# A change to a kernel

A Trainium2 kernel in raw Bass. Each change is traced through the code before it is run; then its result is given, and at the end why.

## The inputs

From the reference program:

~~~python
D_MODEL = 1024
BATCH = 1
SEQ = 256
DEPTH = 2
GRID_W = 64
CTX_LEN = 256
HEAD_DIM = 64
NORM_EPS = 1e-6
POOL_WIDTH = D_MODEL // 4
POOL_WINDOWS = (2, 4, 8, 16)
POOL_GROUP = POOL_WIDTH // 4
GLA_WIDTH = D_MODEL // 4
GLA_DK = 64
GLA_DV = 64
GLA_HEADS = GLA_WIDTH // GLA_DV
GLA_GATE_RANK = 16
GLA_GATE_NORM = 16.0
GLA_CHUNK = 64
ATTN_WIDTH = D_MODEL // 2
ATTN_Q_HEADS = ATTN_WIDTH // HEAD_DIM
ATTN_KV_HEADS = ATTN_Q_HEADS // 4
ATTN_KV_WIDTH = ATTN_KV_HEADS * HEAD_DIM
Q_BLOCK = 128
ROPE_THETA = 10000.0
MLP_HIDDEN = 4 * D_MODEL
IN_SIZES = (POOL_WIDTH,
            GLA_HEADS * GLA_DK, GLA_HEADS * GLA_DK,
            GLA_WIDTH, GLA_WIDTH,
            GLA_GATE_RANK, GLA_GATE_RANK,
            ATTN_WIDTH, ATTN_KV_WIDTH, ATTN_KV_WIDTH)
IN_WIDTH = sum(IN_SIZES)
MIX_WIDTH = POOL_WIDTH + GLA_WIDTH + ATTN_WIDTH
N_MIXERS = 2
RMS_EPS = 1e-6
L2_EPS = 1e-6
GDN_HEADS = 8
GDN_DK = 128
GDN_DV = 128
GDN_CONV = 4
GDN_CHUNK = 64
N_DIL_GROUPS = 3
def setup_inputs(seed=0):
    out = dict(first_inputs(seed))
    for name, value in second_inputs(seed + 1).items():
        if name != "x":
            out[name + "_2"] = value
    return out
def setup_inputs(seed=0):
    import zlib
    import numpy as np
    out = dict(_drawn_inputs(seed))
    spreads = {}
    factors = {'g_mix': 2.881,
     'b_gate': 7.24,
     'g_gla': 7.588,
     'g_q': 8.0,
     'g_k': 8.0,
     'norm_mix_2': 4.828,
     'norm_ffn_2': 5.134,
     'gdn_norm_w_2': 8.0,
     'dil_q_norm_2': 23.267,
     'dil_k_norm_2': 21.939}
    for name, (base, spread) in spreads.items():
        noise = np.random.default_rng([zlib.crc32(name.encode()), seed]).standard_normal(out[name].shape)
        drawn = base * np.exp(spread * noise) if base else spread * noise
        out[name] = __import__('jax').numpy.asarray(drawn.astype(out[name].dtype))
    for name, factor in factors.items():
        out[name] = (out[name] * factor).astype(out[name].dtype)
    return out
~~~

## The kernel

This version passes the check below. Parts that the changes do not touch are left out, as marked.

~~~python
from contextlib import ExitStack
import numpy as np
import concourse.bass as bass
from concourse import mybir
F32 = mybir.dt.float32
F32R = mybir.dt.float32r
U8 = mybir.dt.uint8
ALU = mybir.AluOpType
ACT = mybir.ActivationFunctionType
AX = mybir.AxisListType
D = 1024
UW = 2080
# ... lines 13 to 28 left out
class Made:
    def __init__(self, ins):
        self.ins = ins
    def then_inc(self, signal, *keys):
        by = signal.up(keys)
        if self.ins is not None:
            self.ins.then_inc(signal.sem, by)
class Engine:
# ... lines 37 to 40 left out
    def wait_ge(self, signal, key):
        if self.eng is None:
            return
        v = signal.at[key]
        if self.held.get(signal, 0) < v:
            self.held[signal] = v
            self.eng.wait_ge(signal.sem, v)
    def matmul(self, o, l, r, start, stop):
        return Made(None if self.eng is None else self.eng.matmul(o, l, r, start=start, stop=stop))
# ... lines 50 to 53 left out
    def transpose(self, o, i, idn):
        return Made(None if self.eng is None else self.eng.transpose(o, i, idn))
    def act(self, o, i, f, **k):
        return Made(None if self.eng is None else self.eng.activation(o, i, f, **k))
    def copy(self, o, i):
        return Made(None if self.eng is None else self.eng.tensor_copy(o, i))
    def tt(self, o, a, b, op):
        return Made(None if self.eng is None else self.eng.tensor_tensor(o, a, b, op))
    def ts(self, o, a, s1, s2, op0, op1=None):
        if self.eng is None:
            return Made(None)
        if s2 is None:
            return Made(self.eng.tensor_scalar(o, a, s1, None, op0))
        return Made(self.eng.tensor_scalar(o, a, s1, s2, op0, op1))
    def stt(self, o, a, s, b, op0, op1):
        return Made(None if self.eng is None else self.eng.scalar_tensor_tensor(o, a, s, b, op0, op1))
    def reduce(self, o, i, op, **k):
        return Made(None if self.eng is None else self.eng.tensor_reduce(o, i, AX.X, op, **k))
    def reciprocal(self, o, i):
        return Made(None if self.eng is None else self.eng.reciprocal(o, i))
# ... lines 74 to 79 left out
class Ring:
    def __init__(self, *banks):
        self.set(*banks)
    def set(self, *banks):
        self.banks, self.n = banks, 0
    def next(self):
        self.n += 1
        return self.banks[(self.n - 1) % len(self.banks)]
class Banks:
    def __init__(self, aps):
        self.aps, self.bank, self.before, self.had = aps, {}, {}, {}
    def take(self, key, ring):
        b = ring.next()
        self.bank[key], self.before[key] = b, self.had.get(b)
        self.had[b] = key
        return self.aps[b]
    def of(self, key):
        return self.aps[self.bank[key]]
class Tile:
    def __init__(self, i, j, name, idx, k0, nk, c0, n):
        self.i, self.j, self.name, self.idx, self.k0, self.nk, self.c0, self.n = i, j, name, idx, k0, nk, c0, n
    def of(self, ap):
        return ap[:, 0:self.nk * self.n].rearrange("p (k n) -> p k n", k=self.nk)
# ... lines 103 to 109 left out
def run(*streams):
    for g in streams:
        for _ in g:
            pass
# ... lines 114 to 119 left out
def program(nc, T, out):
    ctx = ExitStack()
    with ctx:
# ... lines 123 to 129 left out
        AR = sb("AR", 15360)
# ... lines 131 to 136 left out
        X2 = alias("X2", 2048, F32, th0 + 4 * 2048), alias("X3", 2048, F32, th0 + 4 * 6144)
# ... lines 138 to 145 left out
        XR = sb("XR", 4096)
# ... lines 147 to 153 left out
        banks = Banks([ctx.enter_context(nc.psum_tensor(f"ps{i}", [128, 512], F32))[:, :] for i in range(8)])
        gring, ring, oring, aring, lring, pring = [Ring(0) for _ in range(6)]
# ... lines 156 to 159 left out
        IDN, TRIF, TRIB, SSUF, SPRE, ONE16, MSKT, MSKN = [cf(i) for i in range(8)]
# ... lines 161 to 163 left out
        def small(n):
            a = at[0]
            at[0] += n
            assert at[0] <= 1744
            return SM[:, a:a + n]
        NH = small(32)
        VC = small(68)
        BMC = small(96)
        CWC = small(96)
        MODC = small(192).rearrange("p (l s j k) -> p l s j k", l=2, s=2, j=6)
        GS = small(64).rearrange("p (l s j k) -> p l s j k", l=2, s=2, j=2)
        GQK = small(256).rearrange("p (l a d) -> p l a d", l=2, a=2)
        GGLA = small(128).rearrange("p (l d) -> p l d", l=2)
        GNW = small(128)
        DQK = small(128).rearrange("p (a d) -> p a d", a=2)
        ALD = small(16)
        WP = small(256).rearrange("p (l a d) -> p l a d", l=2, a=2)
        ecol = small(8)
        s_pj = [small(8) for _ in range(4)]
        s_at = [small(24) for _ in range(2)]
        s_tn = [small(2) for _ in range(4)]
        s_xg = [small(2) for _ in range(2)]
        s_gl = [small(8) for _ in range(2)]
# ... lines 187 to 193 stand in the diff
        SC2 = CF[:, 1536:1792].rearrange("p (k s) -> p k s", k=8)
        SEL = CF[:, 1792:1794]
        CROW = AR[0:2, 0:1024]
        signals = []
        def signal(name, by=1):
            s = Signal(ctx.enter_context(nc.semaphore(name)), by)
            signals.append(s)
            return s
        ld_c, ld_id, ld_x, ld_ctx, ld_small, ld_wg, ld_cf, ld_mu, ld_gf, ld_row, ld_di, ld_lm, ld_xr, st_out = [
            signal(n, 16) for n in ("ld_c", "ld_id", "ld_x", "ld_ctx", "ld_small", "ld_wg", "ld_cf", "ld_mu",
                                    "ld_gf", "ld_row", "ld_di", "ld_lm", "ld_xr", "st_out")]
        w_land = [signal(f"w_land{i}", 16) for i in range(NRAW)]
        act_c, dve_c, pe_c, pool_c = [signal(n) for n in ("act_const", "dve_const", "pe_const", "pool_const")]
        act_w, dve_w = signal("w_hi"), signal("w_lo")
        pe_gemm = signal("gemm")
# ... lines 209 to 215 stand in the diff
        act_hd, pool_hd, dve_hd = [signal(n) for n in ("hid_act", "hid_pool", "hid_dve")]
        act_gd, dve_gd, pe_gd, pool_gd = [signal(n) for n in ("gdn_act", "gdn_dve", "gdn_pe", "gdn_pool")]
        act_iv, dve_iv, pe_iv, pool_iv = [signal(n) for n in ("inv_act", "inv_dve", "inv_pe", "inv_pool")]
        act_op, dve_op, pe_op, pool_op = [signal(n) for n in ("opd_act", "opd_dve", "opd_pe", "opd_pool")]
        pe, act, dve, pool, sp = [Engine() for _ in range(5)]
        def wait_free(key):
            had = banks.before.get(key)
            if had is None or pe.eng is None:
                return
            for s in signals:
                if ("free", had) in s.at:
                    pe.wait_ge(s, ("free", had))
                    return
            raise KeyError(had)
        tiles, split_tiles, tile_of = [], [], {}
        turns = [0]
        def use(name, idx, k0, nk, c0, n, split=True, own=None):
            key = (name, idx, k0, c0)
# ... lines 234 to 275 left out
        def act_splits(now):
            while due(act.j, now):
                t = split_tiles[act.j]
                had = held(t)
                for h, a, b in halves_of(t):
# ... lines 281 to 283 left out
                    act.act(t.hi[:, a:b], t.raw[:, a:b], ACT.Copy).then_inc(act_w, ("hi", t.i, h))
# ... lines 285 to 297 left out
        def pe_rows(key, ws, tls, lhs, need, r=gring, apart=False):
            n, nk = ws[0][5], sum(w[3] for w in ws)
            for (c, w), ti in row_steps(ws, tls, apart):
# ... lines 301 to 306 left out
                for k in range(t.nk):
                    kk = t.k0 - ws[0][2] + k
                    pe.wait_ge(dve_w, ("lo", t.i, 2 * k // t.nk))
# ... lines 310 to 312 left out
                said = [("used", t.i)] if ti == tls[-1] else []
                if c == len(ws) - 1:
                    said.append(("acc", key, ti))
                if said:
                    m.then_inc(pe_gemm, *said)
                yield
        def act_rows(key, ws, tls, evac=None, apart=False):
# ... lines 320 to 325 left out
        def dve_rows(key, ws, tls, evac=None, apart=False):
# ... lines 327 to 332 left out
        def pool_rows(key, ws, tls, evac=None):
# ... lines 334 to 356 left out
        def act_modulate(m):
# ... lines 358 to 360 left out
            act.act(ROWS, banks.of(("mod", m)), ACT.Copy).then_inc(act_mod, ("free", ("mod", m)), ("row", m))
# ... lines 362 to 368 left out
        def dve_modturn(m):
# ... lines 370 to 372 left out
            dve.copy(MODC[:, l, :, ch // 2, 4 * (ch % 2):4 * (ch % 2) + 4], b[:, 0:8].rearrange("p (k s) -> p s k", s=2)).then_inc(
# ... lines 374 to 378 left out
        def dve_modend(l, c0, c1):
# ... lines 380 to 382 left out
            for sq in range(2):
                dve.tt(MODC[:, l, sq, js], MODC[:, l, sq, js], BMv[:, l, js], ALU.add).then_inc(dve_mod, ("bias", l, c1))
            dve.wait_ge(dve_mod, ("bias", l, c1))
            for j in range(2):
                if c0 <= 6 * j + 2 < c1:
                    for sq in range(2):
                        dve.stt(GS[:, l, sq, j, :], MODC[:, l, sq, 3 * j + 1, :], 1.0, VCv[:, j, l, :], ALU.add, ALU.mult).then_inc(
# ... lines 390 to 418 left out
        def act_square(t, ti, c, junk=None):
            said = ("sq", t, ti, c)
# ... lines 421 to 427 left out
            act.act(o, XRt[:, ti, 512 * c:512 * c + 512], ACT.Square, accum_out=s_tn[ti][:, c:c + 1]).then_inc(act_tn, said)
        def pool_rstd(t, ti):
            s = s_tn[ti]
            pool.wait_ge(act_tn, ("sq", t, ti, 1))
            pool.tt(s[:, 0:1], s[:, 0:1], s[:, 1:2], ALU.add).then_inc(pool_tn, ("sum", t, ti))
            pool.wait_ge(pool_tn, ("sum", t, ti))
            pool.ts(s[:, 0:1], s[:, 0:1], 1.0 / D, EPS, ALU.mult, ALU.add).then_inc(pool_tn, ("mean", t, ti))
            pool.wait_ge(pool_tn, ("mean", t, ti))
            pool.tt(s[:, 0:1], s[:, 0:1], NH[:, 0:1], ALU.pow).then_inc(pool_tn, ("rstd", t, ti))
        def dve_norm(t, ti, had=None, row=None):
# ... lines 438 to 443 left out
            if row is None:
                dve.ts(xb, XRt[:, ti, :], s, None, ALU.mult).then_inc(dve_tn, ("xn", t, ti))
            else:
                dve.stt(xb, XRt[:, ti, :], s, row, ALU.mult, ALU.mult).then_inc(dve_tn, ("xn", t, ti))
# ... lines 448 to 458 left out
        def act_turned(t, ti, modulated):
            hi, _, cs = block(t, ti)
            xb = XNb[ti % 2]
            for h in range(2):
# ... lines 463 to 465 left out
                if not modulated:
                    act.act(hi[:, ks, cs], h4(b), ACT.Copy).then_inc(act_tn, ("hi", t, ti, h))
                    continue
                g, sh, done = gain_of(t, ti)
                if h == 0:
                    act.wait_ge(dve_mod, done)
                    for i in range(4):
                        m = act.act(xb[:, 128 * i:128 * i + 128], b[:, 128 * i:128 * i + 128], ACT.Identity, scale=g[:, i:i + 1],
                                    bias=sh[:, i:i + 1])
# ... lines 475 to 478 left out
                act.act(hi[:, ks, cs], h4(xb[:, 512 * h:512 * h + 512]), ACT.Copy).then_inc(act_tn, ("hi", t, ti, h))
# ... lines 480 to 525 left out
        def sp_start():
            sp.dma(CROW[0:1, :], T["c_ctx"].rearrange("(a n) -> a n", a=1)).then_inc(ld_c, "c_ctx")
            sp.dma(CROW[1:2, :], T["c"]).then_inc(ld_c, "c")
            sp.dma(CF[:, 0:128], T["cf"][:, 0:128]).then_inc(ld_id, "idn")
        def pe_start():
            b = banks.take("crow", ring)
            pe.wait_ge(act_c, "silu")
            pe.wait_ge(ld_id, "idn")
# ... lines 534 to 547 left out
            pe.transpose(b[:, 256:352], CWR, IDN[0:96, 0:96]).then_inc(pe_c, "cols")
            for ti in range(4):
                pe_norm("in0", ti)
        def act_start():
# ... lines 552 to 567 left out
            act.dma(AR[:, 12544:13568], T["mu"]).then_inc(ld_mu, "mu")
# ... lines 569 to 571 left out
        def dve_start():
# ... lines 573 to 575 left out
            dve.wait_ge(ld_id, "idn")
            dve.reduce(SEL, IDN.rearrange("p (g c) -> p c g", g=4)[:, 0:2, :], ALU.add).then_inc(dve_c, "sel")
            dve.wait_ge(pe_c, "crow")
            dve.wait_ge(dve_c, "sc0")
            dve.copy(SC2[:, :, 0:2], banks.of("crow")[:, 0:16].rearrange("p (k s) -> p k s", k=8)).then_inc(dve_c, ("free", "crow"), "sc")
# ... lines 581 to 588 left out
            dve.copy(CWC, b[:, 256:352]).then_inc(dve_c, ("free", "cols"), "cols")
# ... lines 590 to 595 left out
            dve.copy(MU[:, :], AR[:, 12544:13568]).then_inc(dve_c, "mu")
# ... lines 597 to 687 left out
        def act_given(l, n, ti):
# ... lines 689 to 704 left out
            elif n == "pq":
                act.act(PU[ti], ps[:, 0:256], ACT.Copy).then_inc(act_pj, ("p", l, ti))
                act.act(st[:, 0:256], ps[:, 256:512], ACT.Copy).then_inc(act_pj, ("free", ((n, l), ti)), ("row", l, n, ti))
        def act_feature(l, n, ti):
# ... lines 709 to 715 left out
            if n == "akv":
                act.act(KT[:, cs], b[:, 0:128], ACT.Copy).then_inc(act_pj, free, ("kt", l, ti))
            elif n == "aq":
                act.act(QT[sq][:, :, ss], h4(b), ACT.Copy, scale=0.125).then_inc(act_pj, free, ("qt", l, ti))
            else:
                to, scale, what = (GQT, 0.125, "gq") if n == "pq" else (GKT, 1.0, "gk")
                act.act(to[sq][:, :, ss], b[:, 0:256].rearrange("p (a t) -> p a t", a=2), ACT.Copy, scale=scale).then_inc(
                    act_pj, free, (what, l, ti))
        def pool_project(p):
# ... lines 725 to 728 left out
            for s in range(len(steps) + LAG):
                if s < len(steps) and steps[s][1] == 1:
                    n, c, ti = steps[s]
                    if n in ("akv", "aq"):
# ... lines 733 to 735 left out
                        pool.ts(sv, sv, 1.0 / 64, EPS, ALU.mult, ALU.add).then_inc(pool_pj, ("mean", l, n, ti))
# ... lines 737 to 744 left out
        def dve_project(p):
            l = PASSES[p][0]
            steps = PSTEPS[p]
            for s in range(len(steps) + LAG):
# ... lines 749 to 757 left out
                if r := given(steps, s - LAG):
                    if r[0] == "gr":
                        b = banks.of(("f", l, "gr", r[2]))
                        dve.wait_ge(pe_pj, ("turn", l, "gr", r[2]))
                        dve.copy(RT[0:32, 128 * r[2]:128 * r[2] + 128], b[0:32, 0:128]).then_inc(
                            dve_pj, ("free", ("f", l, "gr", r[2])), ("rt", l, r[2]))
                yield
        def dve_given(l, n, ti):
            ps = banks.of(((n, l), ti))
            if n in ("akv", "aq"):
# ... lines 768 to 770 left out
                if n == "akv":
                    dve.copy(UA[:, ti, :], ps[:, 128:256]).then_inc(dve_pj, ("av", l, ti))
                dve.reduce(s[:, 0:nh], st[:, 0:64 * nh].rearrange("p (h d) -> p h d", h=nh), ALU.add).then_inc(dve_pj, ("sum", l, n, ti))
            elif n == "kv":
# ... lines 775 to 777 left out
                if ti < 2:
                    if ti in UPD[l]:
                        dve.copy(UK[:, ti, :], ps[:, 0:256])
                    else:
                        dve.copy(UK[:, ti, :], ps[:, 0:256]).then_inc(dve_pj, free, ("gv", l, ti))
                if ti in UPD[l]:
# ... lines 784 to 786 left out
                    dve.copy(st[:, 0:256], ps[:, 0:256]).then_inc(dve_pj, free, ("gv", l, ti), ("row", l, n, ti))
        def dve_qk(l, n, ti):
# ... lines 789 to 819 left out
            dve.tt(st[:, 0:w], st[:, 0:w], RTM[:, 0:w], ALU.add).then_inc(dve_pj, ("row", *k))
# ... lines 821 to 843 left out
        STEPS = [(qt, a) for qt in range(2) for a in range(4)]
# ... lines 845 to 863 left out
        def pe_attention(l, sq):
            nk = 2 + 2 * sq
            for step in range(len(STEPS) + TAIL):
                if step < len(STEPS):
                    qt, a = STEPS[step]
                    pe.wait_ge(act_pj, ("qt", l, 2 * sq + qt))
                    for tj in range(nk):
                        pe.wait_ge(act_pj, ("kt", l, tj))
                    for v in range(2):
                        p = slice(64 * v, 64 * v + 64)
                        b = att_take("s", l, sq, step, v)
                        if (sq, v) == (0, 1):
                            pe.wait_ge(pe_at, ("s", l, sq, step, 0))
                        pe.matmul(b, QT[sq][p, a, 128 * qt:128 * qt + 128], KT[p, 0:128 * nk], True, True).then_inc(pe_at, ("s", l, sq, step, v))
                u = step - 2
                if 0 <= u < len(STEPS):
                    qt, a = STEPS[u]
# ... lines 881 to 893 left out
                    m.then_inc(pe_at, ("o", l, sq, u))
# ... lines 895 to 914 left out
        def act_exp(l, sq, step, v):
            qt, a = STEPS[step]
# ... lines 917 to 955 left out
        def dve_attention(l, sq):
            for step in range(len(STEPS) + TAIL):
                if step < len(STEPS):
                    qt, a = STEPS[step]
                    mx = s_at[qt][:, 0:8].rearrange("p (v a) -> p v a", v=2)[:, :, a]
# ... lines 961 to 1096 left out
        def pe_gla(l, sq):
# ... lines 1098 to 1110 left out
            if g.full:
                for i in range(2):
                    b = key("cum", i)
                    pe.wait_ge(V, ("la", l, i))
                    for d, tri in enumerate((TRIF, TRIB)):
                        for a in range(2):
                            n0 = 256 * d + 128 * a
# ... lines 1118 to 1149 left out
            for li, s in enumerate(GSTEPS):
# ... lines 1151 to 1159 left out
                for i in range(2):
                    for a in range(2):
                        n0 = 256 * i + 128 * a
# ... lines 1163 to 1171 left out
            for d in range(2):
                for a in range(2):
                    n0 = 256 * d + 128 * a
# ... lines 1175 to 1189 left out
            for i, ti in enumerate(g.tl):
                for f, a in ((0, 0), (0, 1), (1, 0), (1, 1)):
                    h, o = 2 * a + f, bf[f][:, 128 * i + 64 * a:128 * i + 64 * a + 64]
                    p = slice(64 * f, 64 * f + 64)
                    n0 = 512 * f + 256 * i + 128 * a
# ... lines 1195 to 1214 left out
            def of(*k):
                return banks.of(("gla", l, sq, *k)), ("free", ("gla", l, sq, *k))
# ... lines 1217 to 1278 left out
            def of(*k):
                return banks.of(("gla", l, sq, *k)), ("free", ("gla", l, sq, *k))
# ... lines 1281 to 1713 left out
        def act_final():
            for c in range(2):
                for ti in TLS:
# ... lines 1717 to 1719 left out
                    act.act(XNb[ti % 2][:, 512 * c:512 * c + 512], XG[:, ti - 2, 512 * c:512 * c + 512], ACT.Square,
                            accum_out=s_xg[ti - 2][:, c:c + 1]).then_inc(act_tn, ("sq", "gdn", ti, c))
# ... lines 1722 to 1866 left out
        def act_conv(c):
            b = banks.of((("qkv", c), 0))
            act.wait_ge(pe_gemm, ("acc", ("qkv", c), 0))
            for f in range(2):
# ... lines 1871 to 1878 left out
                said = [("free", (("qkv", c), 0))] if f == 1 else []
# ... lines 1880 to 1926 left out
        def dve_l2(c0, scale):
# ... lines 1928 to 1931 left out
            dve.ts(r, banks.of(("l2s", c0))[:, 0:16], 16.0 * scale, EPS * scale, ALU.mult, ALU.add).then_inc(
# ... lines 1933 to 1948 left out
        def act_gates_of_rule():
            act.wait_ge(dve_gd, "ab")
            act.act(BE, BE, ACT.Exp, scale=-1.0).then_inc(act_gd, "be")
# ... lines 1952 to 1954 left out
            act.act(ALD[:, 0:8], ALD[:, 0:8], ACT.Exp).then_inc(act_gd, "ald")
            act.wait_ge(act_gd, "dg0")
            act.act(sv, sv, ACT.Exp, scale=-1.0).then_inc(act_gd, "dg1")
            act.wait_ge(act_gd, "dg1")
            act.act(sv, sv, ACT.Ln, bias=1.0).then_inc(act_gd, "dg2")
        def dve_gates_of_rule():
            sv = s_dg.rearrange("p (t h) -> p t h", t=2)
            dve.wait_ge(act_gd, "be")
            dve.ts(BE, BE, 1.0, None, ALU.add).then_inc(dve_gd, "be1")
            dve.wait_ge(dve_gd, "be1")
            dve.reciprocal(BE, BE).then_inc(dve_gd, "be")
            dve.wait_ge(act_gd, "dg2")
            dve.stt(Av, Av, 0.0, sv, ALU.max, ALU.add).then_inc(dve_gd, "sp")
# ... lines 1968 to 1971 left out
            dve.ts(Av, Av, -16.0, None, ALU.mult).then_inc(dve_gd, "g")
# ... lines 1973 to 2057 left out
        def act_inverses():
            for gi in range(4):
                act.wait_ge(dve_iv, ("ex", gi))
                act.act(EXb[gi], EXb[gi], ACT.Exp, scale=-1.0).then_inc(act_iv, ("ex", gi))
# ... lines 2062 to 2064 left out
            for li in range(1, 7):
                for gi in range(4):
# ... lines 2067 to 2069 left out
                    act.act(CP[gi], banks.of(("c", li, gi))[:, 0:256], ACT.Copy).then_inc(act_iv, ("free", ("c", li, gi)), ("c", li, gi))
# ... lines 2071 to 2074 left out
                for gi in range(4):
                    act.wait_ge(pe_iv, ("t", li, gi))
                    act.act(half(TB[gi], 0, li), half(banks.of(("t", li, gi)), 0, li), ACT.Copy).then_inc(
# ... lines 2078 to 2104 left out
        def dve_inverses():
# ... lines 2106 to 2119 left out
            for gi in range(4):
                dve.wait_ge(pool_iv if gi % 2 else dve_iv, ("mask", 0, gi))
                dve.tt(h4(TB[gi]), mid(IDN, 4), h4(EXb[gi]), ALU.subtract).then_inc(dve_iv, ("t", gi))
                dve.wait_ge(pe_iv, ("mt", gi))
                dve.tt(h4(TTb[gi]), mid(IDN, 4), h4(banks.of(("mt", gi))), ALU.subtract).then_inc(
# ... lines 2125 to 2168 left out
        def act_operands():
            for gi, (ch, hg) in enumerate(GROUPS):
                if ch == 1:
                    act.wait_ge(dve_op, ("ex", gi))
                    act.act(ERb[hg], banks.of(("osum", gi)), ACT.Exp).then_inc(act_op, ("free", ("osum", gi)), ("er", hg))
                ex = OEX[gi % 3]
                act.wait_ge(dve_op, ("ex", gi))
                act.act(ex, ex, ACT.Exp).then_inc(act_op, ("ex", gi))
# ... lines 2177 to 2407 left out
        def act_value(gi):
            act.wait_ge(pe_op, ("val", gi))
            act.act(VN[gi], banks.of(("val", gi)), ACT.Copy).then_inc(act_op, ("free", ("val", gi)), ("vn", gi))
# ... lines 2411 to 2413 left out
        def act_outturn(gi):
# ... lines 2415 to 2417 left out
            act.act(OH[:, 4 * hg:4 * hg + 4, 128 * ch:128 * ch + 128], h4(banks.of(("ot", gi))), ACT.Copy).then_inc(act_op, ("oh", gi))
        def act_chunks():
            act_value(0)
            for hg in range(2):
                act.wait_ge(pe_op, ("wt", hg))
                act.act(NB[2 + hg], banks.of(("wt", hg)), ACT.Copy, scale=-1.0).then_inc(act_op, ("free", ("wt", hg)), ("wt", hg))
            act.wait_ge(pe_op, ("s1", 0))
            act.act(S1[0], banks.of(("s1", 0)), ACT.Copy).then_inc(act_op, ("free", ("s1", 0)), ("s1", 0))
# ... lines 2426 to 2435 left out
        def dve_value(gi):
            dve.wait_ge(pe_op, ("val", gi))
            dve.copy(VN[gi], banks.of(("val", gi))).then_inc(dve_op, ("free", ("val", gi)), ("vn", gi))
        def dve_outsum(gi):
            dve.wait_ge(act_op, ("sq", gi))
            dve.reduce(s_go[gi], h4(VBb[gi]), ALU.add).then_inc(dve_op, ("osum", gi))
# ... lines 2442 to 2450 left out
        def dve_chunks():
            dve_value(1)
            dve.wait_ge(pe_op, ("s1", 1))
            dve.copy(S1[1], banks.of(("s1", 1))).then_inc(dve_op, ("free", ("s1", 1)), ("s1", 1))
# ... lines 2455 to 2468 left out
        def pool_chunks():
            for gi, (ch, hg) in enumerate(GROUPS):
                s = s_go[gi]
                pool.wait_ge(dve_op, ("osum", gi))
                pool.ts(s, s, 1.0 / 128, EPS, ALU.mult, ALU.add).then_inc(pool_op, ("mean", gi))
# ... lines 2474 to 2535 left out
        def act_ffn(l, t):
            def rounded(c):
                _, tb, hi, _ = ffn_parts(c)
                act.wait_ge(pool_hd, ("fm", l, c))
                act.act(hi, tb, ACT.Copy).then_inc(act_hd, ("fh", l, c))
# ... lines 2541 to 2556 left out
        def dve_ffn(l, t):
# ... lines 2558 to 2561 left out
            for c in range(11):
                for x, o in enumerate(ffn_parts(c)[0:2]):
# ... lines 2564 to 2567 left out
                        dve.wait_ge(*((pool_hd, ("fm", l, c - 4)) if x == 0 else (dve_hd, ("f", l, c - 4))))
                    for f in range(2):
                        dve_halves(dve_hd, o[:, 256 * f:256 * f + 256], ("f", l, c, x), f, ("sum", l, c, x, f))
            rest(10)
            dve_out(("fd", l), fd_spec(l), t)
# ... lines 2573 to 2581 stand in the diff
        DSTEPS += [("v", g, c, ti) for g in range(3) for c in range(2) for ti in TLS]
        def d_spec(kind, x):
            c0 = 1536 * DQKS[x][1] + 512 * DQKS[x][0] if kind == "qk" else 3072 + 512 * x
            return spec("dil_w_in_2", 0, 0, 8, c0, 512)
        def d_given(s):
            return DSTEPS[s] if 0 <= s < len(DSTEPS) and DSTEPS[s][2] == 1 else None
# ... lines 2588 to 2590 left out
        def pe_dproject():
            for s in range(len(DSTEPS) + LAG):
                if s < len(DSTEPS):
                    kind, x, c, ti = DSTEPS[s]
                    if c == 0 and ti == 2:
                        g = pe_rows(("d" + kind, x), d_spec(kind, x), TLS, rows_of("dil"), normed("dil"))
                    next(g)
                if (r := d_given(s - LAG)) and r[0] == "qk":
                    x, ti = r[1], r[3]
                    b = banks.take(("dt", x, ti), ring)
                    wait_free(("dt", x, ti))
                    pe.wait_ge(pool_pj, ("drow", x, ti))
                    n = nrm_of(x, ti)[0]
# ... lines 2604 to 2609 stand in the diff
                if s < len(DSTEPS):
                    kind, x, c, ti = DSTEPS[s]
                    if ti == 2:
                        w = d_spec(kind, x)[c]
                        act_splits(tile_of[w[0], w[1], w[2], w[4]])
                    if c == 1 and kind == "qk":
                        n, had, _ = nrm_of(x, ti)
                        act.wait_ge(pe_gemm, ("acc", ("dqk", x), ti))
                        if had:
                            act.wait_ge(pe_pj, ("dturn", *had))
                        act.act(n, banks.of((("dqk", x), ti)), ACT.Square).then_inc(act_pj, ("dsq", x, ti))
                    if c == 1 and kind == "v" and ti == 2:
                        act.wait_ge(pe_gemm, ("acc", ("dv", x), ti))
                        act.act(VD[:, 0, 512 * x:512 * x + 512], banks.of((("dv", x), ti)), ACT.Copy).then_inc(
                            act_pj, ("free", (("dv", x), ti)), ("dv", x))
                if (r := d_given(s - LAG)) and r[0] == "qk":
                    x, ti = r[1], r[3]
                    g, kind = DQKS[x]
                    act.wait_ge(pe_pj, ("dturn", x, ti))
# ... lines 2629 to 2634 stand in the diff
                if c == 1 and kind == "qk":
                    sv = nrm_of(x, ti)[2]
                    pool.wait_ge(dve_pj, ("dsum", x, ti))
                    pool.ts(sv, sv, 1.0 / 64, EPS, ALU.mult, ALU.add).then_inc(pool_pj, ("dmean", x, ti))
                    pool.wait_ge(pool_pj, ("dmean", x, ti))
                    pool.tt(sv, sv, NH[:, 0:8], ALU.pow).then_inc(pool_pj, ("drstd", x, ti))
                if (r := d_given(s - 1)) and r[0] == "qk":
                    x, ti = r[1], r[3]
# ... lines 2643 to 2648 stand in the diff
                kind, x, c, ti = DSTEPS[s]
                if ti == 2:
                    w = d_spec(kind, x)[c]
                    dve_splits(tile_of[w[0], w[1], w[2], w[4]])
                if c == 1 and kind == "qk":
                    n, _, sv = nrm_of(x, ti)
                    dve.wait_ge(act_pj, ("dsq", x, ti))
                    dve.reduce(sv, n.rearrange("p (h d) -> p h d", h=8), ALU.add).then_inc(dve_pj, ("dsum", x, ti))
                if c == 1 and kind == "v" and ti == 3:
                    dve.wait_ge(pe_gemm, ("acc", ("dv", x), ti))
                    dve.copy(VD[:, 1, 512 * x:512 * x + 512], banks.of((("dv", x), ti))).then_inc(dve_pj, ("free", (("dv", x), ti)), ("dv", x))
                if (r := d_given(s - 1)) and r[0] == "qk":
                    x, ti = r[1], r[3]
                    n, _, sv = nrm_of(x, ti)
# ... lines 2663 to 2776 stand in the diff
        def advance(g, n):
            for _ in range(n):
                next(g)
        def part(g, n):
            for _ in range(n):
                next(g, None)
# ... lines 2783 to 2829 left out
        def pe_program():
# ... lines 2831 to 2850 left out
            lring.set(6, 7)
            next(order)
            gring.set(0, 1, 2, 3)
            lring.set(4, 5)
            ring.set(6, 7)
            next(order)
            aring.set(0, 1, 2)
            lring.set(3, 4, 5)
            oring.set(6)
            ring.set(7)
            next(order)
            gring.set(0, 1, 2, 3)
            ring.set(4, 5, 6)
            run(order)
            pe_final()
            ring.set(5, 6, 7)
            oring.set(4)
            pe_gdn()
# ... lines 2869 to 2877 stand in the diff
        def act_program():
            act_start()
            run(common_order(act_project, act_attention, act_pooling, act_gla, act_mods, act_work, lambda sq, _: act_next(sq)))
# ... lines 2881 to 2888 stand in the diff
            dve_start()
            run(common_order(dve_project, dve_attention, dve_pooling, dve_gla, dve_mods, dve_work, lambda sq, _: dve_next(sq)))
# ... lines 2891 to 2898 stand in the diff
            pool_start()
            order = common_order(pool_project, nothing, nothing, pool_gla, nothing, pool_work, lambda sq, _: pool_next(sq))
            advance(order, 2)
            pool.wait_ge(pe_gl[0], ("turn", 0))
            pool.dma(XRt[:, 0:2, :], T["ctx"][0].rearrange("(t p) d -> p t d", p=128)).then_inc(ld_xr, ("rows", 0))
            next(order)
# ... lines 2905 to 2907 left out
            advance(order, 3)
            pool.wait_ge(pe_at, ("s", 1, 1, len(STEPS) - 1, 1))
            pool_row("gdn")
            next(order)
# ... lines 2912 to 2914 left out
            pool.wait_ge(pe_at, ("o", 1, 1, len(STEPS) - 1))
            pool.wait_ge(dve_pj, ("row", 1, "akv", 3))
            pool.dma(GF, T["g_final"].partition_broadcast(128)).then_inc(ld_gf, "gf")
            run(order)
            pool_final()
            pool_gdn()
            pool.wait_ge(dve_tn, ("xn", "ffn0", 3))
# ... lines 2922 to 2928 stand in the diff
            pool_ffn(1)
        def sp_program():
            sp_start()
            load_weights()
# ... lines 2933 to 2944 left out
        banks.had = {}
# ... lines 2946 to 2998 left out
    for g, (span, dil) in enumerate(((128, 1), (128, 4), (128, 16))):
# ... lines 3000 to 3023 left out
~~~

## The check

Each version is built for the chip and then run in the instruction-level simulator with its race detector on. The run must end, and the outputs must be finite and agree with the reference within bounds. A version can fail by a data race, a semaphore race, a deadlock, NaN or inf, wrong values, a read of memory that it has not written, or a refusal by the build. The simulator fills memory that was never written with NaN and refuses most reads of bytes that still belong to an earlier tile. The race detector takes semaphore waits and drains, with what follows from them, as order. Queue order serves between TensorE's matmuls and transposes, except in the row-tile case below; on another engine it does not order a compute instruction's write after an earlier compute instruction's read, whatever the distance. It also counts as data races, when nothing orders them, two engines on one PSUM bank and 32-partition quadrant, reads included; two matmuls from different row tiles of one tiling mode into one bank and quadrant; and two Pool instructions in which different Q7 cores both read or both write the same 16 partitions, the cores being counted from each operand's start partition. A wait on an engine's compute instruction covers its earlier compute instructions. Most reads of SBUF or PSUM bytes last written under another tensor's name are refused, padding included.

## Change 1, to the kernel above

~~~diff
--- before.py
+++ after.py
@@ -187,7 +187,7 @@
         s_l2 = [small(16) for _ in range(2)]
         s_dg = small(16)
         s_go = [small(4) for _ in range(4)]
-        s_da = [small(3) for _ in range(8)]
+        s_dau = small(24)
         RT = R8[:, 0:512]
         WG = R8[:, 512:1536].rearrange("p (l n) -> p l n", l=2)
         ROWS = CF[:, 1024:1536]
@@ -209,7 +209,7 @@
         act_mod, pe_mod, dve_mod = signal("mod_row"), signal("mod_turn"), signal("mod_col")
         act_tn, pool_tn, dve_tn, pe_tn = [signal(n) for n in ("norm_act", "norm_rstd", "norm_dve", "norm_turn")]
         act_pj, pool_pj, dve_pj, pe_pj = [signal(n) for n in ("feat_act", "feat_pool", "feat_dve", "feat_turn")]
-        pe_at, act_at, dve_at = [signal(n) for n in ("att_pe", "att_act", "att_dve")]
+        pe_at, act_at, dve_at, pool_at = [signal(n) for n in ("att_pe", "att_act", "att_dve", "att_pool")]
         pe_mx, act_mx, dve_mx = [signal(n) for n in ("mix_pe", "mix_act", "mix_dve")]
         pe_gl, act_gl, dve_gl, pool_gl = [[signal(f"{n}{q}") for q in range(2)] for n in ("gla_pe", "gla_act", "gla_dve", "gla_pool")]
         pe_ga, act_ga, dve_ga, dve_rs, pool_rs = [signal(n) for n in ("gate_pe", "gate_act", "gate_dve", "res_dve", "res_pool")]
@@ -2573,9 +2573,11 @@
         QTd, KTd = [AR[:, 3072 * i:3072 * i + 3072].rearrange("p (c t) -> p c t", c=12) for i in range(2)]
         VD = AR[:, 6144:9216].rearrange("p (t n) -> p t n", t=2)
         NRM = [AR[:, 9216 + 512 * i:9728 + 512 * i] for i in range(4)]
-        PBd = [AR[:, 11264 + 768 * i:12032 + 768 * i] for i in range(3)]
-        PTd = [XR[:, 768 * i:768 * i + 768] for i in range(2)]
-        LG = [X2[0][:, 768 * i:768 * i + 768] for i in range(2)]
+        LG = [[X2[i][:, 768 * v:768 * v + 768] for v in range(2)] for i in range(2)]
+        PBd = [[AR[:, 9216 + 1536 * i + 768 * v:9984 + 1536 * i + 768 * v] for v in range(2)] for i in range(3)]
+        PTd = [[x[:, 768 * v:768 * v + 768] for v in range(2)] for x in (XR[:, 0:1536], AR[:, 13824:15360])]
+        DG = [[XR[:, 1536 + 256 * i + 128 * v:1664 + 256 * i + 128 * v] for v in range(2)] for i in range(2)]
+        DSM = [(s[0:2], s[2:4], s[4:6]) for s in [[s_dau[:, 6 * i + j:6 * i + j + 1] for j in range(6)] for i in range(4)]]
         DI = PMD[:, 0:1536].rearrange("p (t g n) -> p t g n", t=2, g=3)
         DQKS = [(g, kind) for g in range(3) for kind in range(2)]
         DSTEPS = [("qk", x, c, ti) for x in range(6) for c in range(2) for ti in TLS]
@@ -2604,6 +2606,7 @@
                     for i in range(4):
                         m = pe.transpose(b[:, 128 * i:128 * i + 128], n[:, 128 * i:128 * i + 128], IDN)
                     m.then_inc(pe_pj, ("dturn", x, ti))
+                yield
         def act_dproject():
             act.wait_ge(pe_gemm, ("acc", (("fd", 0), 1), 3))
             for s in range(len(DSTEPS) + LAG):
@@ -2629,6 +2632,7 @@
                     dst = (KTd if kind else QTd)[:, 4 * g:4 * g + 4, 128 * ti - 256:128 * ti - 128]
                     act.act(dst, h4(banks.of(("dt", x, ti))), ACT.Copy, scale=1.0 if kind else 0.125).then_inc(
                         act_pj, ("free", ("dt", x, ti)), "dqk")
+                yield
         def pool_dproject():
             for s in range(len(DSTEPS)):
                 kind, x, c, ti = DSTEPS[s]
@@ -2643,6 +2647,7 @@
                     n3 = nrm_of(x, ti)[0].rearrange("p (h d) -> p h d", h=8)
                     pool.wait_ge(dve_pj, ("dnorm", x, ti))
                     pool.tt(n3, n3, mid(DQK[:, DQKS[x][1], :], 8), ALU.mult).then_inc(pool_pj, ("drow", x, ti))
+                yield
         def dve_dproject():
             dve.wait_ge(pe_gemm, ("acc", (("fd", 0), 1), 3))
             for s in range(len(DSTEPS)):
@@ -2663,114 +2668,161 @@
                     dve.wait_ge(pool_pj, ("drstd", x, ti))
                     dve.tt(n.rearrange("p (h d) -> p h d", h=8), banks.of((("dqk", x), ti)).rearrange("p (h d) -> p h d", h=8),
                            last(sv, 64), ALU.mult).then_inc(dve_pj, ("free", (("dqk", x), ti)), ("dnorm", x, ti))
-        DUNITS = [(h, qt) for h in range(8) for qt in range(2)]
+                yield
+        DUNITS = [(c, qt) for c in range(4) for qt in range(2)]
+        DTAIL = 3
         def slope(g, h):
             return float(np.float32(2.0) ** np.float32(-8.0 * (8 * g + h + 1) / 24.0))
+        def dil(project, attention):
+            advance(project, len(DSTEPS) - 4)
+            next(attention)
+            advance(project, 2)
+            next(attention)
+            run(project, attention)
+        def d_logits(u):
+            n = 128 * (DUNITS[u][1] + 1)
+            def of(v, g):
+                if n == 128:
+                    return ("ds", u, v), 128 * g
+                return (("ds", u, v), 256 * g) if g < 2 else (("ds", u, 2), 256 * v)
+            return n, of
+        def d_banks(u):
+            return range(3 if DUNITS[u][1] else 2)
+        def d_turned(u):
+            if DUNITS[u][1] == 0:
+                return [[(v, 0, 3)] for v in range(2)]
+            return [[(0, 0, 4)], [(1, 0, 4)], [(0, 4, 2), (1, 4, 2)]]
         def pe_dattention():
-            for step in range(len(DUNITS) + 3):
+            for step in range(len(DUNITS) + DTAIL):
+                if step == 2:
+                    ring.set(0, 1, 2, 3, 7, 5, 6)
                 if step < len(DUNITS):
-                    h, qt = DUNITS[step]
-                    n, p = 128 * (qt + 1), slice(64 * (h % 2), 64 * (h % 2) + 64)
-                    b1, b2 = [banks.take(("ds", j, step), ring) for j in range(2)]
-                    wait_free(("ds", 0, step))
-                    wait_free(("ds", 1, step))
+                    c, qt = DUNITS[step]
+                    n, of = d_logits(step)
+                    for j in d_banks(step):
+                        banks.take(("ds", step, j), ring)
+                    for j in d_banks(step):
+                        wait_free(("ds", step, j))
                     pe.wait_ge(act_pj, "dqk")
-                    for g in range(3):
-                        o = b1[:, 256 * g:256 * g + n] if g < 2 else b2[:, 0:n]
-                        m = pe.matmul(o, QTd[p, 4 * g + h // 2, 128 * qt:128 * qt + 128], KTd[p, 4 * g + h // 2, 0:n], True, True)
-                    m.then_inc(pe_at, ("ds", step))
+                    for x in range(3):
+                        for v, g in ((0, x), (1, (x + 2) % 3)):
+                            p = slice(64 * v, 64 * v + 64)
+                            key, o = of(v, g)
+                            if qt and (v, g) == (0, 2):
+                                pe.wait_ge(pe_at, ("ds", step, 1, 2))
+                            pe.matmul(banks.of(key)[:, o:o + n], QTd[p, 4 * g + c, 128 * qt:128 * qt + 128], KTd[p, 4 * g + c, 0:n],
+                                      True, True).then_inc(pe_at, ("ds", step, v, g))
                 u = step - 2
                 if 0 <= u < len(DUNITS):
-                    nk = 3 * (DUNITS[u][1] + 1)
-                    pe.wait_ge(dve_at, ("dn", u))
-                    for c0 in range(0, nk, 4):
-                        key = ("dp", u, c0)
-                        b = banks.take(key, ring)
-                        wait_free(key)
-                        for i in range(min(4, nk - c0)):
-                            m = pe.transpose(b[:, 128 * i:128 * i + 128], PBd[u % 3][:, 128 * (c0 + i):128 * (c0 + i) + 128], IDN)
-                        m.then_inc(pe_at, key)
+                    pe.wait_ge(pool_at, ("dg", u))
+                    for j, blocks in enumerate(d_turned(u)):
+                        banks.take(("dp", u, j), ring)
+                        wait_free(("dp", u, j))
+                        b, x = banks.of(("dp", u, j)), 0
+                        for v, k0, nk in blocks:
+                            pe.wait_ge(act_at, ("de", u, v))
+                            for k in range(k0, k0 + nk):
+                                m = pe.matmul(b[:, 128 * x:128 * x + 128], PBd[u % 3][v][:, 128 * k:128 * k + 128], DG[u % 2][v], True, True)
+                                x += 1
+                        m.then_inc(pe_at, ("dp", u, j))
                 u = step - 3
                 if 0 <= u < len(DUNITS):
-                    h, qt = DUNITS[u]
-                    nq, p = qt + 1, slice(64 * (h % 2), 64 * (h % 2) + 64)
-                    if h % 2 == 0 and qt == 0:
-                        banks.take(("do", h // 2), oring)
-                        wait_free(("do", h // 2))
-                    b = banks.of(("do", h // 2))
-                    pe.wait_ge(act_at, ("dp", u, 0))
-                    if nq == 2:
-                        pe.wait_ge(dve_at, ("dp", u, 4))
+                    c, qt = DUNITS[u]
+                    nq = qt + 1
+                    if qt == 0:
+                        banks.take(("do", c), oring)
+                        wait_free(("do", c))
+                    b = banks.of(("do", c))
+                    for j in d_banks(u):
+                        pe.wait_ge(act_at, ("dp", u, j))
                     for x in range(3):
                         pe.wait_ge(act_pj, ("dv", x))
                         pe.wait_ge(dve_pj, ("dv", x))
                     for i in range(3 * nq):
                         g, kt = i // nq, i % nq
-                        m = pe.matmul(b[p, 128 * qt:128 * qt + 128], VD[:, kt, 512 * g + 64 * h:512 * g + 64 * h + 64],
-                                      PTd[u % 2][:, 128 * i:128 * i + 128], i == 0, i == 3 * nq - 1)
+                        for v in range(2):
+                            n0 = 512 * g + 128 * c + 64 * v
+                            m = pe.matmul(b[64 * v:64 * v + 64, 128 * qt:128 * qt + 128], VD[:, kt, n0:n0 + 64],
+                                          PTd[u % 2][v][:, 128 * i:128 * i + 128], i == 0, i == 3 * nq - 1)
                     m.then_inc(pe_at, ("do", u))
+                yield
         def act_dattention():
-            for step in range(len(DUNITS) + 3):
+            for step in range(len(DUNITS) + DTAIL):
                 if step < len(DUNITS):
                     n = 128 * (DUNITS[step][1] + 1)
-                    s = s_da[step % 8]
-                    act.wait_ge(dve_at, ("dm", step))
+                    mx, l, _ = DSM[step % 4]
                     if step >= 3:
-                        act.wait_ge(pe_at, ("dp", step - 3, 4 if DUNITS[step - 3][1] else 0))
-                    act.act(PBd[step % 3][:, 0:3 * n], LG[step % 2][:, 0:3 * n], ACT.Exp, bias=s[:, 0:1], accum_out=s[:, 1:2]).then_inc(
-                        act_at, ("de", step))
+                        for j in d_banks(step - 3):
+                            act.wait_ge(pe_at, ("dp", step - 3, j))
+                    for v in range(2):
+                        act.wait_ge(dve_at, ("dm", step, v))
+                        act.act(PBd[step % 3][v][:, 0:3 * n], LG[step % 2][v][:, 0:3 * n], ACT.Exp, bias=mx[v], accum_out=l[v]).then_inc(
+                            act_at, ("de", step, v))
                 u = step - 2
                 if 0 <= u < len(DUNITS):
-                    n = 128 * min(4, 3 * (DUNITS[u][1] + 1))
-                    act.wait_ge(pe_at, ("dp", u, 0))
                     if u >= 2:
                         act.wait_ge(pe_at, ("do", u - 2))
-                    act.act(PTd[u % 2][:, 0:n], banks.of(("dp", u, 0))[:, 0:n], ACT.Copy).then_inc(
-                        act_at, ("free", ("dp", u, 0)), ("dp", u, 0))
+                    for j, blocks in enumerate(d_turned(u)):
+                        act.wait_ge(pe_at, ("dp", u, j))
+                        b, x = banks.of(("dp", u, j)), 0
+                        for v, k0, nk in blocks:
+                            m = act.act(PTd[u % 2][v][:, 128 * k0:128 * k0 + 128 * nk], b[:, 128 * x:128 * x + 128 * nk], ACT.Copy)
+                            x += nk
+                        m.then_inc(act_at, ("free", ("dp", u, j)), ("dp", u, j))
                 u = step - 3
-                if 0 <= u < len(DUNITS) and u % 4 == 3:
-                    c = u // 4
+                if 0 <= u < len(DUNITS) and DUNITS[u][1]:
+                    c = DUNITS[u][0]
                     act.wait_ge(pe_at, ("do", u))
                     act.wait_ge(pe_gemm, ("acc", ("dv", 2), 3))
                     act.act(OH[:, c, :], banks.of(("do", c))[:, 0:256], ACT.Copy).then_inc(act_at, ("doh", c))
+                yield
+        def pool_dattention():
+            pool.wait_ge(ld_id, "idn")
+            for step in range(len(DUNITS) + DTAIL):
+                u = step - 1
+                if 0 <= u < len(DUNITS):
+                    r = DSM[u % 4][2]
+                    pool.wait_ge(dve_at, ("dr", u))
+                    if u >= 2:
+                        for j in d_banks(u - 2):
+                            pool.wait_ge(pe_at, ("dp", u - 2, j))
+                    for v in range(2):
+                        m = pool.ts(DG[u % 2][v], IDN, r[v], None, ALU.mult)
+                    m.then_inc(pool_at, ("dg", u))
+                yield
         def dve_dattention():
             dve.wait_ge(ld_di, "di")
-            for step in range(len(DUNITS) + 3):
+            for step in range(len(DUNITS) + DTAIL):
                 if step < len(DUNITS):
-                    h, qt = DUNITS[step]
-                    n = 128 * (qt + 1)
-                    s, lg = s_da[step % 8], LG[step % 2]
-                    dve.wait_ge(pe_at, ("ds", step))
-                    if step >= 2:
-                        dve.wait_ge(act_at, ("de", step - 2))
-                    for g in range(3):
-                        b = banks.of(("ds", g // 2, step))
-                        o = b[:, 256 * g:256 * g + n] if g < 2 else b[:, 0:n]
-                        dve.stt(lg[:, n * g:n * g + n], DI[:, qt, g, 0:n], -slope(g, h), o, ALU.mult, ALU.add).then_inc(
-                            dve_at, ("dl", step), *([("free", ("ds", g // 2, step))] if g else []))
-                    dve.wait_ge(dve_at, ("dl", step))
-                    dve.reduce(s[:, 0:1], lg[:, 0:3 * n], ALU.max, negate=True).then_inc(dve_at, ("dm", step))
+                    c, qt = DUNITS[step]
+                    n, of = d_logits(step)
+                    mx = DSM[step % 4][0]
+                    for v in range(2):
+                        lg = LG[step % 2][v]
+                        if step >= 2:
+                            dve.wait_ge(act_at, ("de", step - 2, v))
+                        for g in range(3):
+                            key, o = of(v, g)
+                            dve.wait_ge(pe_at, ("ds", step, *((0, 2) if qt and g == 2 else (v, 1) if qt or v else (v, 2))))
+                            said = [("free", ("ds", step, v))] if g == (1 if qt else 2) else [("free", ("ds", step, 2))] if g == 2 and v else []
+                            dve.stt(lg[:, n * g:n * g + n], DI[:, qt, g, 0:n], -slope(g, 2 * c + v), banks.of(key)[:, o:o + n],
+                                    ALU.mult, ALU.add).then_inc(dve_at, ("dl", step, v), *said)
+                        dve.wait_ge(dve_at, ("dl", step, v))
+                        dve.reduce(mx[v], lg[:, 0:3 * n], ALU.max, negate=True).then_inc(dve_at, ("dm", step, v))
                 u = step - 1
                 if 0 <= u < len(DUNITS):
-                    n = 128 * (DUNITS[u][1] + 1)
-                    s, p = s_da[u % 8], PBd[u % 3]
-                    dve.wait_ge(act_at, ("de", u))
-                    dve.reciprocal(s[:, 2:3], s[:, 1:2]).then_inc(dve_at, ("dr", u))
-                    dve.wait_ge(dve_at, ("dr", u))
-                    dve.ts(p[:, 0:3 * n], p[:, 0:3 * n], s[:, 2:3], None, ALU.mult).then_inc(dve_at, ("dn", u))
-                u = step - 2
+                    _, l, r = DSM[u % 4]
+                    for v in range(2):
+                        dve.wait_ge(act_at, ("de", u, v))
+                        m = dve.reciprocal(r[v], l[v])
+                    m.then_inc(dve_at, ("dr", u))
+                u = step - 3
                 if 0 <= u < len(DUNITS) and DUNITS[u][1]:
-                    dve.wait_ge(pe_at, ("dp", u, 4))
-                    if u >= 2:
-                        dve.wait_ge(pe_at, ("do", u - 2))
-                    dve.copy(PTd[u % 2][:, 512:768], banks.of(("dp", u, 4))[:, 0:256]).then_inc(
-                        dve_at, ("free", ("dp", u, 4)), ("dp", u, 4))
-                u = step - 3
-                if 0 <= u < len(DUNITS) and u % 4 == 3:
-                    c = u // 4
+                    c = DUNITS[u][0]
                     dve.wait_ge(act_at, ("doh", c))
                     dve.tt(OL[:, c, :], banks.of(("do", c))[:, 0:256], OH[:, c, :].bitcast(F32), ALU.subtract).then_inc(
                         dve_at, ("free", ("do", c)), ("dol", c))
+                yield
         def dil_need(k, ti):
             pe.wait_ge(dve_at, ("dol", k))
         DIL_OUT = [spec("dil_w_out_2", 0, 0, 4, 512 * c, 512) for c in range(2)]
@@ -2869,9 +2921,7 @@
             ring.set(4, 5, 6)
             pe_ffn(0, "dil")
             ring.set(5, 6, 7)
-            pe_dproject()
-            ring.set(0, 1, 2, 3, 5, 6, 7)
-            pe_dattention()
+            dil(pe_dproject(), pe_dattention())
             ring.set(4, 5, 6)
             pe_out("do", DIL_OUT, rows_of("dil"), dil_need, "ffn1")
             pe_ffn(1, None)
@@ -2881,8 +2931,7 @@
             act_final()
             act_gdn()
             act_ffn(0, "dil")
-            act_dproject()
-            act_dattention()
+            dil(act_dproject(), act_dattention())
             act_out("do", DIL_OUT, "ffn1")
             act_ffn(1, None)
         def dve_program():
@@ -2891,8 +2940,7 @@
             dve_final()
             dve_gdn()
             dve_ffn(0, "dil")
-            dve_dproject()
-            dve_dattention()
+            dil(dve_dproject(), dve_dattention())
             dve_out("do", DIL_OUT, "ffn1")
             dve_ffn(1, None)
         def pool_program():
@@ -2922,7 +2970,7 @@
             pool_row("dil")
             pool_ffn(0)
             pool_out("dil")
-            pool_dproject()
+            dil(pool_dproject(), pool_dattention())
             pool.wait_ge(dve_tn, ("xn", "dil", 3))
             pool_row("ffn1")
             pool_out("ffn1")
~~~

### Trace

1. The hunks, in order.
- `s_da` (8×3 columns of `SM`) becomes `s_dau = small(24)`: the same total.
- One more semaphore, `pool_at`.
- `LG` in `X2[0]` and `X2[1]`, columns 0:1536. `PBd` in `AR[9216:13824]`. `PTd` in `XR[0:1536]` and `AR[13824:15360]`. `DG` in `XR[1536:2048]`. `DSM` has four sets of six columns.
- The four `*_dproject` functions become generators.
- A unit is now a head pair `(c, qt)`, 8 units. `dil` interleaves projection and attention. The transposes become matmuls against `DG`. `pool_dattention` is new. The PSUM ring is switched at step 2.
- The four programs call `dil`.

2. Bounds and new operands. `PBd[2][1]` ends at 9984+3072+768 = 13824, and `PTd[1]` ends at 15360, the size of `AR`. `DG[1][1]` is 1920:2048, below `XRt[:, 2:4]`. `DSM` reaches column 23 of 24. `pool.ts(DG[u % 2][v], IDN, r[v], None, ALU.mult)` has SBUF operands only, all starting at partition 0, so each Q7 core keeps its own 16 partitions in both instructions. No tensor grows.

3. Interleave. `DSTEPS` has 24 "qk" and 12 "v" entries, 36 in all. The order is project 0–31, attention 0, project 32–33, attention 1, the remaining project steps, then attention 2–10. Pool and DVE yield 36 times and are advanced 34, so neither runs dry. Attention 0 waits on "dqk", last raised at s = 23+LAG. The value of LAG is left out; any value up to 8 puts it before step 32.
Can the new order cycle? ACT's Exp of unit 0 needs `dm` from DVE, which needs PE's `ds` 0, issued before project 32. ACT's Exp of unit 1 needs `ds` 1, issued after project 33, whose splits ACT and DVE issue by s = 32. Every wait points backwards.

4. Bank ring by hand. After 12 `dt` takes on (5,6,7), `ds0` gets 5,6 and `ds1` gets 7,5,6. The latter waits on the last `dt` in bank 7 and on the frees of `ds0` from DVE step 0. The ring then becomes (0,1,2,3,7,5,6):
- step 2: `ds2` 0,1; `dp0` 2,3
- step 3: `ds3` 7,5,6; `dp1` 0,1,2
- step 4: `ds4` 3,7; `dp2` 5,6
- step 5: `ds5` 0,1,2; `dp3` 3,7,5
- step 6: `ds6` 6,0; `dp4` 1,2
- step 7: `ds7` 3,7,5; `dp5` 6,0,1
- step 8: `dp6` 2,3
- step 9: `dp7` 7,5,6

Each previous holder is freed in an earlier step: `ds` u by DVE step u, `dp` u by ACT step u+2. For example, `dp3` at step 5 needs `ds4` (DVE step 4) and `("dp",2,0)` (ACT step 4). Banks 0–3 at step 2 go through `wait_free` on their earlier keys. No take waits on its own step.

5. Row tiles. v = 0 uses rows 0–63 and v = 1 rows 64–127. The Trainium skill, "PSUM — Partial Sum Buffer", says different row tiles must not write one bank at the same time. The issue order is (0,0),(1,2),(0,1),(1,0),(0,2),(1,1). With qt = 0 each v has its own bank. With qt = 1 the bank `("ds",u,2)` is written by (1,2) at columns 256:512 and by (0,2) at 0:256. The line `pe.wait_ge(pe_at, ("ds", step, 1, 2))` stands before (0,2) and separates them. When a bank changes v between units, as bank 5 does from `ds0` to `ds1`, the order runs through the DVE read and `wait_free`.

6. DVE reads of the logit banks. Could PE still be writing the bank being read?
- qt = 0, v = 0: the last write is (0,2) and the wait is `(v, 2)`.
- qt = 0, v = 1: the last write is (1,1) and the wait is `(v, 1)`.
- qt = 1, g < 2: the last writes are (0,1) and (1,1), and the wait is `(v, 1)`.
- qt = 1, g = 2: the last write is (0,2) and the wait is `(0, 2)`.

The frees come at g = 2 for qt = 0. For qt = 1 they come at g = 1, and the third bank is freed at g = 2, v = 1, its last reader. Every taken key has a free.

7. Small columns, period 4. `mx` of step+4 is written after DVE's wait on `("de", step+2, v)`, which covers ACT's read at step. `l` of step+4 is written after `("dm", step+4, v)`, which covers DVE's earlier reciprocal. For `r` of u+4 against Pool's read at u the chain is: `de` u+4 follows `dp` u+1, which follows `("dg", u+1)`, which covers `dg` u. The first reciprocal and the first Pool `ts` carry no increment, and the second instruction's increment covers each.

8. SBUF reuse. `LG` is rewritten after `("de", step - 2, v)`, and `reduce` waits on `("dl", step, v)`. `PBd` is rewritten after all `dp` banks of step−3, `PTd` after `("do", u - 2)`, and `DG` after the `dp` banks of u−2. `PBd[0]` and part of `PBd[1]` now lie over `NRM` (9216:11264). The last readers of `NRM` are the `dturn` transposes, and ACT has waited on each `("dturn", x, ti)` before attention 0, so the Exp write follows them. The removed `("dn", u)` wait is replaced by waits on `dg` and `de` before the matmuls. Each new buffer is written under its own name before its first read.
The lines that place the "dil" rows relative to `X2`/`X3`, and the earlier users of `AR[13568:15360]` and `XR[1536:2048]`, are left out.

9. Output bank 4. The two v groups interleave on partitions 0–63 and 64–127, each with start at `i == 0`. The same skill page states that groups in different quadrants of one bank are independent. The qt = 1 start clears bits and not data, after qt = 0 has finished. ACT reads after `("do", u)`, DVE after `doh`, and the next c after `("free", ("do", c))`. At step s, DVE's `doh` wait needs ACT step s, then PE step s, then ACT's copies from step s−1: no cycle.

10. Values. The matmul with `PBd` block [q,k] as lhsT and diag(r) as rhs gives P[q,k]·r[q] at [k,q], which is the normalised transpose. Block k of `LG` is g·nq+kt, matching `g, kt = i // nq, i % nq`. The third bank holds blocks 4,5 of v = 0 then v = 1, and ACT copies them in the same order. The head is 2c+v in `slope`, in `QTd[p, 4 * g + c]` and in `n0`.

11. Pool tail. `pool_row("ffn1")` now issues after the last `dg` (step 8). No printed attention line waits on it, so the delay forms no cycle.

12. Weighing. No fault appears in the printed lines. The riskiest new access is the shared third logit bank written from two row tiles, closed by `pe.wait_ge(pe_at, ("ds", step, 1, 2))`. Next is the Exp write over `NRM`, closed by the `dturn` waits. The remaining doubt is the early `LG` write while projection steps 32–35 still run, where the layout is left out. The forecast is a pass.

Verdict before the run: it passes the check (chance of passing: 77 in 100).

### Result

The version passed the check. It also gave the right result on a Trainium2 chip.

## Why change 1 passed

A near version failed with a data race:

~~~text
PsumBankConflict: PSUM bank conflict (core 0): DVE READ(ps5) and the earlier PE WRITE(ps5) both use PSUM bank 5, partitions 0-31, and nothing orders them: the earlier instruction is PE instruction #7978 and engine DVE is only synchronized with PE instructions through #7974.
Prior Instruction I-9312 :  PE Matmult out=[dt.float32@ps5_set+256:[[512, 128], [1, 128]]] in=[dt.float32@AR_set+5120:[[15360, 64], [1, 128]], dt.float32@AR_set+2048:[[15360, 64], [1, 128]]] start_tensor_calc=True stop_tensor_calc=True tile_size=(64, 128) tile_position=(0, 0)  update:S[att_pe]++1
[cut]
~~~

From that version to this one:

~~~diff
--- before.py
+++ after.py
@@ -2804,5 +2804,5 @@
                         for g in range(3):
                             key, o = of(v, g)
-                            dve.wait_ge(pe_at, ("ds", step, v, g))
+                            dve.wait_ge(pe_at, ("ds", step, *((0, 2) if qt and g == 2 else (v, 1) if qt or v else (v, 2))))
                             said = [("free", ("ds", step, v))] if g == (1 if qt else 2) else [("free", ("ds", step, 2))] if g == 2 and v else []
                             dve.stt(lg[:, n * g:n * g + n], DI[:, qt, g, 0:n], -slope(g, 2 * c + v), banks.of(key)[:, o:o + n],
~~~

The tightest place is the DVE read of the logit banks. For `qt` = 0 the three blocks g of one v share a bank, at columns `128 * g`, and PE issues (0,0),(1,2),(0,1),(1,0),(0,2),(1,1). The rule is in the message and in the Trainium skill, "PSUM — Partial Sum Buffer": two engines on one bank and quadrant collide even at disjoint columns.

The near version waited on `("ds", step, v, g)`, the block's own matmul only. The write in the message, I-9312, is (0,2) of unit 0: output `ps5_set+256` is `128 * 2`, `AR_set+2048` is `QTd` block 8, and `AR_set+5120` is 3072+2048, `KTd` block 8. It is the fourth matmul after (0,0), which matches #7978 against #7974. The read is therefore likely v = 0, g = 0, synchronized only through (0,0).

This version waits for the last writer of each bank: `(0, 2) if qt and g == 2 else (v, 1) if qt or v else (v, 2)`. That gives (0,2) and (1,1) for `qt` = 0, (0,1) and (1,1) for `qt` = 1, and (0,2) for the third bank. Before the change one `("ds", step)` increment on the last matmul gave this order.

The trace in hindsight. Step 6 decided it, matching each DVE wait to the last PE write of the bank read. Step 4's bank 5 for `ds0` agrees with the near version's message. Step 12 ranked the row-tile wait as the riskiest access, while the near version broke at step 6's wait; no version without the row-tile wait is shown. Step 2 (`XRt` layout), step 3 (LAG) and step 8 (the "dil" rows against `X2`/`X3`, earlier users of `AR` and `XR`) rested on left-out lines. The pass settles those doubts, the early `LG` write among them.

To carry over. When one increment after a group of matmuls is split into one per matmul and several outputs share a PSUM bank, list the issue order and check that each reader waits for the last write to that bank, not only the write to its own columns.
